# A change to a kernel

A Trainium2 kernel in raw Bass. Each change is traced through the code before it is run; then its result is given, and at the end why.

## The inputs

From the reference program:

~~~python
D_MODEL = 1024
BATCH = 1
SEQ = 512
DEPTH = 1
SSM_HEADS = 16
SSM_HEAD_DIM = 64
SSM_WIDTH = SSM_HEADS * SSM_HEAD_DIM
SSM_GROUPS = 2
SSM_STATE = 128
CONV_WIDTH = 4
CHUNK = 128
CONV_DIM = SSM_WIDTH + 2 * SSM_GROUPS * SSM_STATE
ATT_HEADS = 16
ATT_HEAD_DIM = 64
ATT_WIDTH = ATT_HEADS * ATT_HEAD_DIM
Q_BLOCK = 128
MIX_WIDTH = SSM_WIDTH + ATT_WIDTH
D_FF = 4 * D_MODEL
SPLITS = [SSM_WIDTH,
          SSM_WIDTH + CONV_DIM,
          SSM_WIDTH + CONV_DIM + SSM_HEADS,
          SSM_WIDTH + CONV_DIM + SSM_HEADS + ATT_WIDTH,
          SSM_WIDTH + CONV_DIM + SSM_HEADS + 2 * ATT_WIDTH,
          SSM_WIDTH + CONV_DIM + SSM_HEADS + 3 * ATT_WIDTH]
IN_COLS = SPLITS[-1] + ATT_HEADS
DEEPNORM_ALPHA = (2.0 * DEPTH) ** 0.25
DEEPNORM_BETA = (8.0 * DEPTH) ** -0.25
LN_EPS = 1e-5
RMS_EPS = 1e-5
CHUNK_2 = 64
N_PREV_CHUNKS = 8
BAND = N_PREV_CHUNKS + 1
D_MIX = D_MODEL
HEAD_DIM = 64
ATTN_WIDTH = D_MIX // 2
N_ATTN_HEADS = ATTN_WIDTH // HEAD_DIM
CONV_K = 3
def setup_inputs(seed=0):
    out = dict(first_inputs(seed))
    for name, value in second_inputs(seed + 1).items():
        if name != "x":
            out[name + "_2"] = value
    return out
def setup_inputs(seed=0):
    import zlib
    import numpy as np
    out = dict(_drawn_inputs(seed))
    spreads = {}
    factors = {'b_ada': 2.808,
     'conv_b': 8.0,
     'ssm_norm_w': 2.728,
     'ln1_b': 4.015,
     'ln2_b': 4.179,
     'q_norm_g_2': 8.0,
     'k_norm_g_2': 8.0,
     'rel_bias_2': 8.0}
    for name, (base, spread) in spreads.items():
        noise = np.random.default_rng([zlib.crc32(name.encode()), seed]).standard_normal(out[name].shape)
        drawn = base * np.exp(spread * noise) if base else spread * noise
        out[name] = __import__('jax').numpy.asarray(drawn.astype(out[name].dtype))
    for name, factor in factors.items():
        out[name] = (out[name] * factor).astype(out[name].dtype)
    return out
~~~

## The kernel

This version passes the check below. Parts that the changes do not touch are left out, as marked.

~~~python
from contextlib import ExitStack
import numpy as np
import concourse.bass as bass
from concourse import mybir
F32 = mybir.dt.float32
F32R = mybir.dt.float32r
ALU = mybir.AluOpType
ACT = mybir.ActivationFunctionType
AX = mybir.AxisListType.X
P = 128
S = 512
D = 1024
TB = S // P
KT = D // P
# ... lines 15 to 26 left out
QUARTERS = FF // D
# ... lines 28 to 34 left out
U_XBC = 1
# ... lines 36 to 42 left out
U_FF1 = U_WO2 + 4
QK_UNITS = tuple(range(U_QK, U_QK + 2)) + tuple(range(U_QK1, U_QK1 + 6))
FF_OPS = 11
U_QKV2 = U_FF1 + FF_OPS * QUARTERS
# ... lines 47 to 57 left out
N_FF1 = (6, 2)
N_QKV2 = N_FF1
# ... lines 60 to 68 left out
M_H, M_X1, M_N2, M_MIX = 0, 8, 24, 40
R_H, R_SSM, R_X1, R_N2, R_N3 = 0, 8, 16, 32, 48
OP_M1, OP_M2, OP_M6, OP_M5, OP_M7, OP_M3, OP_M4 = range(4, FF_OPS)
# ... lines 72 to 77 stand in the diff
S_S1, S_S3, S_S2, S_S4 = range(1, 5)
READ_M1, READ_M6, READ_M5, READ_M7, READ_M3, READ_M4, READ_M2 = range(7)
READS_Q = 12
HALVES_Q = 6
LN_ITEMS = [[(pair, 4 * half + k) for half in range(2) for pair in range(2) for k in range(4)], [(pair, k) for pair in range(2) for k in range(8)]]
XS_BANKS = (4, 5)
XBC_BANK = (1, 2, 3, 0)
# ... lines 85 to 100 left out
class Link:
    def __init__(self, eng, sem):
        self.eng, self.sem, self.n, self.extra = eng, sem, 0, 0
    def __call__(self, ins):
        self.n += 1
        ins.then_inc(self.sem, 1)
# ... lines 107 to 112 left out
def build(nc, x, c, w_ada, b_ada, w_in, conv_w, conv_b, dt_bias, a_log, d_skip, ssm_norm_w, f_bias,
# ... lines 114 to 116 left out
    with ExitStack() as ctx:
        def sb(name, shape, dt=F32):
            return ctx.enter_context(nc.sbuf_tensor(name, shape, dt))
        def sem(name):
            return ctx.enter_context(nc.semaphore(name))
        bank = [ctx.enter_context(nc.psum_tensor(f"bank{b}", [P, 512], F32)) for b in range(8)]
        raw = sb("raw", [P, 2, 2048])
        w_hi = sb("w_hi", [P, 2, 2048], F32R)
        w_lo = sb("w_lo", [P, 2, 2048], F32R)
# ... lines 126 to 159 left out
        yacc = view(10240, TB, D)
# ... lines 161 to 167 left out
        x1 = view(14336, TB, D)
        row = view(18432, 4, D)
        rl = view(0, 2, S)
        sq = view(4096, KT, S)
# ... lines 172 to 219 left out
        w_hi_made, w_lo_made, ticks = sem("w_hi_made"), sem("w_lo_made"), sem("ticks")
        evac = [sem("evac0"), sem("evac1")]
# ... lines 222 to 259 left out
        qk_sq, qk_rs, qk_made, q2_t, q2_made = sem("qk_sq"), sem("qk_rs"), sem("qk_made"), sem("q2_t"), sem("q2_made")
        rel_raw, ext_made = sem("rel_raw"), sem("ext_made")
        ext_out, rel_in, rel_made, pool_in = sem("ext_out"), sem("rel_in"), sem("rel_made"), sem("pool_in")
# ... lines 263 to 269 stand in the diff
        w_ada_v = w_ada[0].rearrange("(k p) n -> p k n", p=P)
        w_out_v = w_out[0].rearrange("(k p) n -> p k n", p=P)
        w_in2_v = w_in_2[0].rearrange("(k p) n -> p k n", p=P)
# ... lines 273 to 289 left out
        def plain(u):
            return u if u < U_QKV2 else u - FF_SKEW
        def landed_at(u):
            return 16 * (plain(u) // 2 + u % 2 + pairs_loaded(u))
        def slot_landed(u0, i, n):
# ... lines 295 to 306 stand in the diff
                order = (READ_M1, READ_M6, READ_M5, READ_M7, READ_M3, READ_M4)
            return reads_before(g) + 2 * order.index(n) + t + 1
        def reads_before(g):
            return READS_Q * g - 4 * (g // QUARTERS)
        def op_slot(buf, slot):
            return buf[1][:, 2 * slot:2 * slot + 2].rearrange("p a (b n) -> p (a b) n", n=256)
        def tile_bank(g, n):
            return n if g == 0 and n < 4 else n % 2
        def c_block(n):
            return {READ_M1: (0, 0), READ_M2: (0, 0), READ_M6: (0, 1), READ_M5: (1, 1), READ_M7: (1, 1), READ_M3: (0, 1), READ_M4: (1, 0)}[n]
# ... lines 317 to 345 left out
        def _(sp):
            def load(i, per, u0, src, k, split=True):
                if split and not (isinstance(i, int) and i * per + u0 < 3):
                    sp.wait_ge(w_lo_made, at(i, per, u0 - 1))
                sp.dma_start(raw[:, u0 % 2].rearrange("p (k n) -> p k n", k=k), src).then_inc(landed[u0 % 2], 16)
# ... lines 351 to 381 left out
            def prelude():
# ... lines 383 to 394 left out
                for half in range(2):
                    cols = slice(512 * half, 512 * half + 512)
# ... lines 397 to 402 left out
            def feed_forward(u0, g0, w1, w2, b_free):
                for i in range(QUARTERS):
# ... lines 405 to 409 left out
                    sp.wait_ge(w_lo_made, u - FF_OPS + OP_M7 + 1 if i else u0 - 1)
                    up(0)
                    sp.wait_ge(w_lo_made, u - FF_OPS + OP_M3 + 1 if i else u0)
                    up(1)
                    if i == 0:
                        for wait in b_free:
                            sp.wait_ge(*wait)
                    else:
                        sp.wait_ge(w_lo_made, u - FF_OPS + OP_M5 + 1)
                    down(b11, 0, 0, b_landed[0])
                    if i:
                        sp.wait_ge(w_lo_made, u - FF_OPS + OP_M4 + 1)
                    down(b21, 1, 0, b_landed[1])
                    for n in (2, 3):
                        sp.wait_ge(w_lo_made, u + n - 1)
                        up(n)
                    for half in range(2):
                        sp.wait_ge(w_lo_made, u + half + 3)
# ... lines 428 to 449 left out
            sp.dma_start(rel_row[0:H2], rel_bias_2[0][:, 1:NREL]).then_inc(rel_raw, 16)
# ... lines 451 to 458 left out
                    late_ada(LATE_FIRST + 2 + LATE_STEP.index(s - 1))
            for b in range(2):
                rows(0, 0, U_WO1 + 2 + b, w_out_v, 4 * b, 512)
# ... lines 462 to 468 stand in the diff
            for b in range(2):
                rows(0, 0, U_QKV2 + 4 + b, w_in2_v, 4 * b, 1024)
            for b in range(4):
# ... lines 472 to 475 left out
            for n in (READ_M2, READ_M7, READ_M3):
                pair, half = c_block(n)
                sp.wait_ge(c_read, reads(2 * QUARTERS - 1, n))
                sp.dma_start(out_v[:, 2 * pair:2 * pair + 2, 512 * half:512 * half + 512], x1[:, 2 * pair:2 * pair + 2, 512 * half:512 * half + 512])\
                    .then_inc(out_sent, 16)
            for t in range(2):
                sp.wait_ge(c_read, reads(2 * QUARTERS - 1, READ_M4, t))
                sp.dma_start(out_v[:, 2 + t, 0:512], x1[:, 2 + t, 0:512]).then_inc(out_sent, 16)
            sp.wait_ge(out_sent, 16 * (TB + 1))
        @block.gpsimd
        def _(pool):
# ... lines 487 to 517 left out
            def ln_root(turn, t):
                pool.wait_ge(ln_var, 4 * turn + t + 1)
                pool.tensor_tensor(st[:, 8 + t:9 + t], mv[:, t, 1:2], nhalf[:, 0:1], ALU.pow).then_inc(ln_rs, 1)
            def both_parts(u0, roots=()):
                pool.wait_ge(landed[u0 % 2], landed_at(u0))
                pool.wait_ge(ticks, 2 * u0 - 2)
                for part in range(4):
# ... lines 525 to 527 left out
                    cols = slice(512 * part, 512 * part + 512)
                    ins = pool.tensor_copy(w_hi[:, u0 % 2, cols], raw[:, u0 % 2, cols])
# ... lines 530 to 534 left out
                    ins = pool.tensor_tensor(w_lo[:, u0 % 2, cols], raw[:, u0 % 2, cols], w_hi[:, u0 % 2, cols].bitcast(F32), ALU.subtract)
                    ins.then_inc(lo_part if part < 3 else w_lo_made, 1)
            def lo(u0, i=0, per=0, parts=None, turn=None, root_at=2):
                pool.wait_ge(w_hi_made, at(i, per, u0 + 1))
                for part in range(4):
                    if part == root_at and turn is not None:
                        for t in range(2):
                            ln_root(turn, t)
                    cols = slice(512 * part, 512 * part + 512)
                    if part and parts:
                        last.then_inc(parts, 1)
                    last = pool.tensor_tensor(w_lo[:, u0 % 2, cols], raw[:, u0 % 2, cols], w_hi[:, u0 % 2, cols].bitcast(F32), ALU.subtract)
                last.then_inc(w_lo_made, 1)
# ... lines 548 to 558 left out
            def cum_rows(pair):
                if pair >= 2:
                    pool.wait_ge(s_mm, 2 * pair)
                for half in range(2):
                    hc, _ = k_pair(pair, half)
# ... lines 564 to 606 left out
            for part in range(4):
                if part % 2 == 0:
                    pool.wait_ge(w_hi_made, 1 + part // 2)
                cols = slice(512 * part, 512 * part + 512)
                ins = pool.tensor_tensor(w_lo[:, U_XBC % 2, cols], raw[:, U_XBC % 2, cols], w_hi[:, U_XBC % 2, cols].bitcast(F32), ALU.subtract)
# ... lines 612 to 626 left out
            def add_squares(pair):
                pool.wait_ge(square_made, pair + 1)
                if pair == 1:
                    ins = pool.tensor_tensor(square_sum, tmp[:, 0], tmp[:, 1], ALU.add)
                else:
                    pool.wait_ge(square_added, pair - 1)
                    ins = pool.tensor_tensor(square_sum, square_sum, tmp[:, pair % 2], ALU.add)
# ... lines 634 to 659 left out
            pool.memset(yacc, 0.0).then_inc(acc0, 1)
            def ff_lo(u0, i, n):
                u, src = u0 + FF_OPS * i + n, op_source(u0, n)
                pool.wait_ge(w_hi_made, u + 1)
                for part in range(4):
                    cols = slice(512 * part, 512 * part + 512)
                    if part == 3 and n == 0 and i:
                        pool.wait_ge(w_lo_made, u)
                    ins = pool.tensor_tensor(w_lo[:, u % 2, cols], src[:, cols], w_hi[:, u % 2, cols].bitcast(F32), ALU.subtract)
                    if part == 3:
                        ins.then_inc(w_lo_made, 1)
                    elif n == 0 and i:
                        ins.then_inc(c0_lo, 1)
            def unit(v):
                return v.rearrange("p (k n) -> p k n", k=4)
            def feed_forward(u0, g0, w2):
# ... lines 676 to 683 left out
                for i in range(QUARTERS):
# ... lines 685 to 695 left out
                    pool.wait_ge(w_lo_made, u + OP_M1 + 1)
# ... lines 697 to 702 left out
                    pool.dma_start(b21, t2_sum, accum_op=ALU.add).then_inc(t4_in, 16)
                    if i < QUARTERS - 1:
                        pool.wait_ge(t4_in, 16 * g + 16)
# ... lines 706 to 714 stand in the diff
            relative_tiles()
            lo(U_QKV2 + 2, parts=lo_part)
            relative_mask()
            lo(U_QKV2 + 3, parts=qkv_part)
            rms_root(2, EPS2)
            lo(U_QKV2 + 4, parts=qkv_part)
            for half in range(2):
                head_root(0, half)
            lo(U_QKV2 + 5, parts=qkv_part)
# ... lines 724 to 755 left out
        def _(act):
            link = Link(act, act_link)
            def hi(u0, i=0, per=0, late=0):
                act.wait_ge(landed[u0 % 2], landed_at(u0))
                if not (isinstance(i, int) and i * per + u0 < 3):
                    act.wait_ge(ticks, at(i, 2 * per, 2 * u0 - 2 + late))
                act.activation(w_hi[:, u0 % 2], raw[:, u0 % 2], ACT.Copy).then_inc(w_hi_made, 1)
            def turned_hi(r0, buf, k, b, scale, bias=None):
                act.wait_ge(turned, r0 + k + 1)
                if bias is None:
                    act.activation(a_hi[buf][:, k], bank[b][:], ACT.Copy, scale=scale).then_inc(a_hi_made, 1)
# ... lines 767 to 798 left out
            def read_rows(u0, s, dst, scale=None, ts=range(TB)):
                for t in ts:
                    act.wait_ge(ticks, 2 * u0 + 3 + t // 2)
                    act.activation(dst(t), bank[4 * s + t][:], ACT.Copy, scale=scale(t) if scale else 1.0).then_inc(evac[s], 1)
# ... lines 803 to 826 left out
            def att_high(pair):
                if pair == 0:
                    act.wait_ge(ticks, 2 * U_WO1)
                act.wait_ge(o_made, 2 * pair + 2)
                act.activation(a_hi[0][:, pair], att[:, pair], ACT.Copy, scale=v1[:, V_ATT + pair:V_ATT + pair + 1]).then_inc(a_hi_made, 1)
# ... lines 832 to 837 left out
            def copy_probT(h, dst):
                if h:
                    act.wait_ge(o_mm, h)
                for m, (b, n) in enumerate(zip(PT_BANKS[h // 16], (4, 4, 2))):
                    act.wait_ge(pt_t, 3 * h + m + 1)
# ... lines 843 to 849 stand in the diff
                    act.wait_ge(b_landed[n - OP_M1], 16 * g + 16)
                elif n == OP_M3:
                    act.wait_ge(landed[(u0 + 1) % 2], slot_landed(u0, i, 5))
                elif n == OP_M6 and i:
                    act.wait_ge(t2_in, t2_copied(g))
                elif n == OP_M6:
                    act.wait_ge(t2_made, 2 * (g // QUARTERS) + 2)
                else:
                    act.wait_ge({OP_M5: t1_in, OP_M7: t3_in, OP_M4: t4_in}[n], 16 * g + 16)
                act.wait_ge(ticks, 2 * u - 2)
                act.activation(w_hi[:, u % 2], op_source(u0, n), ACT.Copy).then_inc(w_hi_made, 1)
            def split_high(src, slot, ks=slice(0, 4)):
                act.activation(op_slot(a_hi, slot)[:, ks], src, ACT.Copy).then_inc(op_hi, 1)
            def feed_forward(u0, g):
# ... lines 864 to 867 left out
                for j in range(KT):
                    if j in early:
                        ff_hi(u0, g, early[j])
                    act.wait_ge(ticks, 2 * u + j + 1)
                    if j >= 2:
                        act.wait_ge(sq_made, 8 * g + j - 1)
# ... lines 874 to 877 left out
                    act.activation(sq[:, j], rl[:, j % 2], ACT.Square).then_inc(sq_made, 1)
                    if j == 3:
                        act.wait_ge(sq_made, 8 * g + 4)
                        split_high(sq[:, 0:4, 0:256], 0)
                    elif j == 6:
                        act.wait_ge(sq_made, 8 * g + 7)
                        split_high(sq[:, 4:7, 0:256], 1, slice(0, 3))
# ... lines 885 to 892 stand in the diff
                act.wait_ge(sq_made, 8 * g + 8)
                split_high(sq[:, 7:8, 0:256], 1, slice(3, 4))
                act.wait_ge(s_made, 4 * g + S_S2)
                split_high(sq[:, 0:4, 0:256], 2)
                split_high(s1_sum, 3)
                if last:
                    act.wait_ge(z_made, TB)
                    copy_product(READ_M1, OP_M1, 1.0)
                ff_hi(u0, g, OP_M6)
                split_high(sq[:, 0:4, 256:512], 0)
                ff_hi(u0, g, OP_M5)
                act.wait_ge(s_made, 4 * g + S_S4)
# ... lines 905 to 916 stand in the diff
                act.wait_ge(cleared, 2)
                for at_, src, n, side in ((V_BADA, b_ada, 48, 0), (V_CONVB, conv_b, CT, 0),
                                          (V_SSM, ssm_norm_w, KT, 0), (V_ATT, attn_norm_w, KT, 1), (V_N1, norm1_g_2, KT, 1),
# ... lines 920 to 932 left out
            def gate_rows():
                act.wait_ge(late_made, 1)
                for turn in range(2):
                    gate = mod[:, 16 + 24 * turn:24 + 24 * turn]
                    act.dma_start(gate_d[turn].rearrange("(k p) -> p k", p=P), gate,
                                  allow_slow_non_contiguous=True).then_inc(gate_out, 16)
            def gate_everywhere(turn, place):
                act.dma_start(row[:, place], bass.AP(gate_d.tensor, D * turn, [[0, P], [1, D]])).then_inc(gate_in[turn], 16)
# ... lines 941 to 944 left out
            act.activation(dt_hi, dt_raw, ACT.Copy).then_inc(dt_hi_made, 1)
# ... lines 946 to 953 left out
            def copy_xs(m):
# ... lines 955 to 958 left out
                act.activation(dst, bank[XS_BANKS[m % 2]][:], ACT.Copy).then_inc(xs_made, 1)
            def conv_silu(n):
                q = XBC_ORDER[n]
                act.wait_ge(evac[0], 4 * N_XBC[0] + n + 1)
                act.activation(xbc[:, q], xbc[:, q], ACT.Silu).then_inc(conv_act, 1)
            def read_z(d):
                for n in (2 * d, 2 * d + 1):
                    act.wait_ge(ticks, 2 * U_Z + 2 * d + 2)
# ... lines 967 to 1111 left out
            act.activation(st[:, 0:4], bank[2][:, 0:4], ACT.Copy).then_inc(y_sq, 4)
            for n in (6, 7):
                wo1_tile(n)
            hi(U_WO2 + 1)
            hi(U_WO2 + 2)
            hi(U_WO2 + 3)
            hi(U_WO2 + 4)
            for t in range(2):
                normalize(0, t)
# ... lines 1121 to 1129 stand in the diff
                if js[0] == 0:
                    normalize(1, 1, (1,))
            act.wait_ge(w_hi_made, U_QKV2 + 2)
            hi(U_QKV2 + 2)
            hi(U_QKV2 + 3)
            junk = view(10240, D)
            squares(2, x1, junk, ln_made, lambda t: 4 + t + 1)
            hi(U_QKV2 + 4)
# ... lines 1138 to 1146 left out
            act.activation(tmp[:, 1], bank[4][:], ACT.Copy).then_inc(rrow_made, 1)
# ... lines 1148 to 1153 left out
            def mix_hi(j):
                act.wait_ge(tile_made, M_MIX + j + 1)
                act.activation(a_hi[1][:, MIX_K[j]], tmp[:, 0], ACT.Copy).then_inc(a_hi_made, 1)
            def band_high(pair):
                act.wait_ge(o_made, 16 + 2 * pair + 2)
                act.activation(a_hi[1][:, pair], att2[:, pair % 2], ACT.Copy).then_inc(band_hi, 1)
# ... lines 1160 to 1191 left out
        def _(dve):
# ... lines 1193 to 1206 left out
            def maxima(h, src):
                if h:
                    dve.wait_ge(mx_made, h)
                for q in range(TB):
                    ins = dve.reduce_max(rinv[:, 0, q:q + 1], src(q), AX)
# ... lines 1212 to 1233 left out
            def half_stats(t, half, last=1):
                ins = dve.bn_stats(stat[:, 2 * t + half], x1[:, t, 512 * half:512 * half + 512])
# ... lines 1236 to 1242 left out
            def normalize_half(turn, t, half):
                dve.wait_ge(ln_rs, 4 * turn + t + 1)
                part = x1[:, t, 512 * half:512 * half + 512]
                dve.tensor_scalar(part, part, mv[:, t, 0:1], st[:, 8 + t:9 + t], ALU.subtract, ALU.mult).then_inc(xhat_last, 1)
# ... lines 1247 to 1260 left out
            def gain(turn, ts=range(TB)):
                dve.wait_ge(turned, (R_X1, R_N2)[turn] + 16)
                dve.wait_ge(rows_in, 32 * turn + 32)
                for t in ts:
                    link(dve.tensor_tensor(x1[:, t], x1[:, t], row[:, 1], ALU.mult))
                    dve.tensor_tensor(x1[:, t], x1[:, t], row[:, 2], ALU.add).then_inc(ln_made, 1)
            def wait_row(u0, p0, t, i=0, u_per=0, p_per=0):
                if t % 2 == 0:
                    dve.wait_ge(even_done, at(i, 2 * p_per, 2 * p0 + t // 2 + 1))
                else:
                    dve.wait_ge(ticks, at(i, 2 * u_per, 2 * u0 + 3 + t // 2))
            def split_low(g, n, src, slot, ks=slice(0, 4)):
                dve.wait_ge(op_hi, SPLITS_Q * g + n)
                dve.tensor_tensor(op_slot(a_lo, slot)[:, ks], src, op_slot(a_hi, slot)[:, ks].bitcast(F32), ALU.subtract).then_inc(op_lo, 1)
            def act_sums(g, ks, signalled):
                up, down = slice(0, 256), slice(256, 512)
                lower = slice(4 + ks.start, 4 + ks.stop)
                for n, dst, a, b in ((S_S1, s1_sum[:, ks], sq[:, ks, down], sq[:, lower, down]), (S_S3, sq[:, ks, down], sq[:, ks, up], sq[:, ks, down]),
                                     (S_S2, sq[:, ks, up], s1_sum[:, ks], sq[:, ks, up])):
                    ins = dve.tensor_tensor(dst, a, b, ALU.subtract)
                    if signalled:
                        ins.then_inc(s_made, 1)
                        dve.wait_ge(s_made, 4 * g + n)
                    else:
                        link(ins)
# ... lines 1286 to 1297 stand in the diff
                    if op == OP_M2 and half:
                        dve.wait_ge(w_lo_made, u)
                    dve.tensor_tensor(w_lo[:, u % 2, cols], src[:, cols], w_hi[:, u % 2, cols].bitcast(F32), ALU.subtract)                        .then_inc(w_lo_made if half else prod_lo, 1)
            def feed_forward(u0, g, add, last=None):
                i = g % QUARTERS
                u = u0 + FF_OPS * i
                even, odd = raw[:, u0 % 2], raw[:, (u0 + 1) % 2]
                final = last is not None
# ... lines 1306 to 1319 left out
                dve.wait_ge(sq_made, 8 * g + 7)
# ... lines 1321 to 1323 left out
                dve.wait_ge(sq_made, 8 * g + 8)
# ... lines 1325 to 1327 left out
                if not final:
                    read_product(u, g, READ_M1, OP_M1, add)
                split_low(g, A_S2, sq[:, 0:4, 0:256], 2)
                product_lo(u0, g, OP_M6)
                dve.wait_ge(op_lo, SPLITS_Q * g + A12B)
                dve.tensor_tensor(sq[:, 4:8, 0:256], sq[:, 4:8, 0:256], sq[:, 0:4, 0:256], ALU.add).then_inc(s_made, 1)
                if i == QUARTERS - 1 and not final:
                    read_product(u, g, READ_M2, OP_M2, add, READ_M1)
                split_low(g, A_S1, s1_sum, 3)
                if final:
# ... lines 1338 to 1352 stand in the diff
                    split_low(g, A_S3, sq[:, 0:4, 256:512], 0)
                    product_lo(u0, g, OP_M7)
                    read_product(u, g, READ_M5, OP_M5, add)
                    split_low(g, A_S4, sq[:, 4:8, 0:256], 1)
                    product_lo(u0, g, OP_M3)
                    read_product(u, g, READ_M7, OP_M7, add, READ_M5)
                    split_low(g, A22, sq[:, 4:8, 256:512], 2)
                    product_lo(u0, g, OP_M4)
                    read_product(u, g, READ_M3, OP_M3, add, READ_M6)
                    read_product(u, g, READ_M4, OP_M4, add)
            def weigh(acc, src, before, signal, middle=None, between=None, blocks=KT):
# ... lines 1364 to 1366 left out
                for k in range(1, blocks):
# ... lines 1368 to 1371 left out
                    ins = dve.scalar_tensor_tensor(acc, src(k), cact[:, k:k + 1], acc, ALU.mult, ALU.add)
                    if k < blocks - 1:
                        link(ins)
                    else:
                        ins.then_inc(signal, 1)
# ... lines 1377 to 1379 left out
            def start():
# ... lines 1381 to 1391 left out
                for k in range(KT):
                    if k == 1:
                        dve.wait_ge(xbc_half, 16)
                        dve.tensor_copy(w_hi[:, U_XBC % 2, 0:1024], raw[:, U_XBC % 2, 0:1024]).then_inc(w_hi_made, 1)
                    elif k == 3:
                        dve.wait_ge(landed[U_XBC % 2], 16)
                        dve.tensor_copy(w_hi[:, U_XBC % 2, 1024:2048], raw[:, U_XBC % 2, 1024:2048]).then_inc(w_hi_made, 1)
# ... lines 1399 to 1407 left out
            def softplus(part):
# ... lines 1409 to 1427 left out
                else:
# ... lines 1429 to 1434 left out
                    for ch in range(TB):
                        cols = slice(ch * P, ch * P + P)
# ... lines 1437 to 1440 left out
            def convolve(n):
                q = XBC_ORDER[n]
                dve.wait_ge(tap_made, n + 1)
                for lag in (1, 2, 3):
                    w = V_CONVW + (3 - lag) * CT + q
                    ins = dve.scalar_tensor_tensor(xbc[:, q, lag:], bank[XBC_BANK[n % 4]][:, 0:S - lag], v0[:, w:w + 1],
# ... lines 1447 to 1465 left out
            def ssd():
# ... lines 1467 to 1487 left out
                for ch in range(TB):
# ... lines 1489 to 1501 left out
                    if ch:
                        for g in range(2):
                            part = slice(512 * g, 512 * g + 512)
                            d = e[:, 0, 8 * g:8 * g + 8].unsqueeze(2).broadcast_to([P, 8, HD])
                            ins = dve.tensor_tensor(by_head(off[:, part]), by_head(bank[2 + g][:]), d, ALU.mult)
# ... lines 1507 to 1563 left out
            def pooling(n):
                u = cp[:, 6 + n]
                for po, place, w in ((0, 0, 2 if n == 0 else 8), (64, 1, 4 if n == 0 else 16)):
# ... lines 1567 to 1569 left out
                    ins = dve.scalar_tensor_tensor(u[h, 16:], cp[h, place, 16:], 1.0 / w, u[h, 16:], ALU.mult, ALU.subtract)
# ... lines 1571 to 1641 left out
            for t in range(TB):
                ins = dve.tensor_tensor(yacc[:, t], yacc[:, t], row[:, 0], ALU.mult)
# ... lines 1644 to 1648 left out
            for half in range(2):
                for t in range(TB):
                    part = slice(512 * half, 512 * half + 512)
                    wait_row(U_WO2 + 2 * half, P_WO2 + half, t)
                    dve.scalar_tensor_tensor(x1[:, t, part], bank[4 * half + t][:], st[:, 4 + t:5 + t], row[:, 0, part],
                                             ALU.mult, ALU.mult).then_inc(evac[half], 1)
# ... lines 1655 to 1658 left out
                    dve.wait_ge(evac[half], 4 * N_WO2[half] + t + 1)
                    dve.tensor_tensor(x1[:, t, part], x1[:, t, part], yacc[:, t, part], ALU.add).then_inc(sum_made, 1)
# ... lines 1661 to 1667 left out
            def accumulate(t, part, product, negative):
                dve.tensor_tensor(yacc[:, t, part], yacc[:, t, part], product[:], ALU.subtract if negative else ALU.add).then_inc(c_read, 1)
            def residual():
                for t in range(TB):
                    link(dve.tensor_tensor(yacc[:, t], yacc[:, t], row[:, 3], ALU.mult))
                    dve.scalar_tensor_tensor(x1[:, t], x1[:, t], ALPHA, yacc[:, t], ALU.mult, ALU.add).then_inc(z_made, 1)
            def block_of(n):
                pair, half = c_block(n)
                return slice(2 * pair, 2 * pair + 2), slice(512 * half, 512 * half + 512)
            def gate(n):
                ts, part = block_of(n)
                dve.wait_ge(c_read, reads(QUARTERS - 1, n))
                block_ = yacc[:, ts, part]
                link(dve.tensor_tensor(block_, block_, row[:, 3, part].unsqueeze(1).broadcast_to([P, 2, 512]), ALU.mult))
            def add_block(n, made):
                ts, part = block_of(n)
                dve.tensor_tensor(x1[:, ts, part], x1[:, ts, part], yacc[:, ts, part], ALU.add).then_inc(sum_made, 1)
# ... lines 1685 to 1687 left out
            def add_copied(n, op, copied):
                u = U_FF1 + FF_OPS * (QUARTERS - 1)
                dve.wait_ge(x_read, copied)
                read_product(u, QUARTERS - 1, n, op, accumulate)
            def gate_product(t, part, product, negative):
                dve.tensor_tensor(yacc[:, t, part], product[:], row[:, 3, part], ALU.mult).then_inc(c_read, 1)
            def finish(step):
                if step == 0:
                    add_copied(READ_M2, OP_M2, 2)
# ... lines 1697 to 1716 stand in the diff
                feed_forward(U_FF1, i, accumulate)
            dve.wait_ge(gate_in[1], 16)
            dve.wait_ge(ln_made, 4)
            dve.wait_ge(c_read, reads_before(QUARTERS - 1))
            residual()
            feed_forward(U_FF1, QUARTERS - 1, accumulate, finish)
# ... lines 1723 to 1726 left out
            def read_cp(n):
                dve.wait_ge(rrow_made, 1)
                dve.wait_ge(ticks, 2 * U_CP + n + 1)
# ... lines 1730 to 1798 left out
        def _(pe):
# ... lines 1800 to 1833 left out
            def row_half(u0, b, s, act_buf, kk0, first, final, wait=None, i=0, per=0, ready=None, parts=None):
                slot = (u0 + b) % 2
                if parts is None:
                    pe.wait_ge(w_lo_made, at(i, per, u0 + b + 1))
                order = [(k, t) for k in range(4) for t in range(TB)] if b == 0 else [(k, t) for t in range(TB) for k in range(4)]
                for m, (k, t) in enumerate(order):
                    kk = kk0 + k
                    if parts is not None and t == 0:
                        if k < 3:
                            pe.wait_ge(parts[0], parts[1] + k + 1)
# ... lines 1844 to 1853 left out
                    if m % 8 == 7:
                        last.then_inc(ticks, 1)
                    elif b == 1 and m % 8 == 3:
                        last.then_inc(even_done, 1)
            def row_pair(u0, s, n_use, act_buf, t0=None, i=0, per=0, uses=0, tstep=0, parts=None):
                if n_use:
                    pe.wait_ge(evac[s], at(i, 4 * uses, 4 * n_use))
                for b in range(2):
                    wait = None if t0 is None else lambda kk: at(i, tstep, t0 + kk + 1)
                    row_half(u0, b, s, act_buf, 4 * b, b == 0, b == 1, wait, i, per, parts=parts and parts[b])
            def turn_pair(turn, pair, half):
                for t in (2 * pair, 2 * pair + 1):
                    if half == 0:
                        if pair == 0:
                            pe.wait_ge(xhat_made, 4 * turn + (t if turn else 2 * t) + 1)
                        else:
                            pe.wait_ge(xhat_last, 4 * turn + t - 1)
                    elif pair == 0:
                        pe.wait_ge(xhat_made, 4 * turn + (t + 3 if turn else 2 * t + 2))
                    else:
                        pe.wait_ge(xhat_last, 4 * turn + t + 1)
                    for k in range(4 * half, 4 * half + 4):
                        last = pe.transpose(turned_item(turn, pair, k)[:, P * (t % 2):P * (t % 2) + P], x1[:, t, P * k:P * k + P], ident[:])
                        if t % 2:
                            last.then_inc(turned, 1)
            def turn_behind(turn, t0, n0, j):
                if turn == 0:
                    if j == 1:
                        pe.wait_ge(evac[1], 4 * n0[1])
                        turn_pair(turn, 1, 0)
                    elif j == 3:
                        pe.wait_ge(a_lo_made, t0 + 4)
                        turn_pair(turn, 0, 1)
# ... lines 1887 to 1893 stand in the diff
                    turn_pair(turn, 1, 0)
# ... lines 1895 to 1915 stand in the diff
                    for j in js:
                        pair, k = LN_ITEMS[0][j]
                        if n0 == 0:
# ... lines 1919 to 1921 left out
                        for n in (n0, n0 + 1):
                            w = slice(256 * k + P * (n % 2), 256 * k + P * (n % 2) + P)
                            last = three(bank[n][:, tokens(pair)], w_hi[:, u % 2, w], w_lo[:, u % 2, w],
                                         a_hi[0][:, k, tokens(pair)], a_lo[0][:, k, tokens(pair)], j == 0, j == 15)
                            if j == 15:
                                last.then_inc(ticks, 1)
# ... lines 1928 to 1937 stand in the diff
                    pe.wait_ge(a_lo_made, T_N2 + j + 1)
                    for t in (2 * pair, 2 * pair + 1):
                        a, w = slice(P * t, P * t + P), slice(512 * (k % 4), 512 * (k % 4) + 512)
                        last = three(bank[t][:], a_hi[0][:, k, a], a_lo[0][:, k, a], w_hi[:, u % 2, w], w_lo[:, u % 2, w],
                                     k == 0, k == KT - 1)
                        if pair and k == 3 and t % 2:
                            last.then_inc(ticks, 3)
                        elif pair and k == 7 and t % 2:
                            last.then_inc(ticks, 1)
# ... lines 1947 to 1949 left out
            def wo1_half(d, b):
# ... lines 1951 to 1964 left out
                last.then_inc(ticks, 1)
# ... lines 1966 to 1977 left out
            def evacuated(n0, n1):
                pe.wait_ge(evac[0], 4 * n0)
                pe.wait_ge(evac[1], 4 * n1)
# ... lines 1981 to 2190 left out
            for s in range(18):
# ... lines 2192 to 2197 left out
                elif s < 14:
                    if s < 4:
                        pe.wait_ge(evac[1], 4 * N_V[1] + s - 1)
# ... lines 2201 to 2232 left out
            def up_tile(u0, g, n):
# ... lines 2234 to 2239 left out
                for k in range(KT):
                    if n == 0 and i and k % 2 == 0:
                        if k < 6:
                            pe.wait_ge(c0_lo, 3 * (g - 1 - g // QUARTERS) + k // 2 + 1)
                        else:
                            pe.wait_ge(w_lo_made, u + 1)
# ... lines 2246 to 2258 stand in the diff
                        pe.wait_ge(relu_read, 4)
                elif op in free:
                    pe.wait_ge(c_read, reads(g, free[op]))
# ... lines 2262 to 2269 stand in the diff
                        pe.wait_ge(op_lo, SPLITS_Q * g + A12B)
                    for t in range(2):
                        a, w = slice(P * t, P * t + P), slice(512 * k, 512 * k + 512)
                        last = three(bank[b + t][:], high[:, k, a], low[:, k, a], w_hi[:, u % 2, w], w_lo[:, u % 2, w], start and k == 0, k == 3, not start)
                        if k == 3:
                            last.then_inc(ticks, 1)
# ... lines 2276 to 2282 stand in the diff
                feed_forward(U_FF1, i, 0 if i else 4)
            first_rows()
            row_pair(U_QKV2 + 2, 1, N_QKV2[1], 0, parts=((lo_part, 6), (qkv_part, 0)))
            row_pair(U_QKV2 + 4, 0, N_QKV2[0] + 1, 0, parts=((qkv_part, 3), (qkv_part, 6)))
            pe.wait_ge(evac[1], 4 * N_WO3[1])
            for t in range(TB):
                last = pe.matmul(bank[4][:, P * t:P * t + P], st[:, 4 + t:5 + t].broadcast_to([P, P]), ident[:], start=True, stop=True)
            last.then_inc(rrow_mm, 1)
            pe.wait_ge(evac[0], 4 * N_WO3[0])
            def cp_tile(n):
                column_tile(U_CP + n // 2, n % 2, 0, bank[CP_BANKS[n % 2]][:])
            def cp_part(n, k0, k1):
# ... lines 2295 to 2303 left out
                if k1 == KT:
                    last.then_inc(ticks, 1)
            def mix_rows(t):
# ... lines 2307 to 2310 left out
                if t in (2, 1):
                    last.then_inc(ticks, 1)
# ... lines 2313 to 2403 left out
~~~

## The check

Each version is built for the chip and then run in the instruction-level simulator with its race detector on. The run must end, and the outputs must be finite and agree with the reference within bounds. A version can fail by a data race, a semaphore race, a deadlock, NaN or inf, wrong values, a read of memory that it has not written, or a refusal by the build. The simulator fills memory that was never written with NaN and refuses most reads of bytes that still belong to an earlier tile. The race detector takes semaphore waits and drains, with what follows from them, as order. Queue order serves between TensorE's matmuls and transposes, except in the row-tile case below; on another engine it does not order a compute instruction's write after an earlier compute instruction's read, whatever the distance. It also counts as data races, when nothing orders them, two engines on one PSUM bank and 32-partition quadrant, reads included; two matmuls from different row tiles of one tiling mode into one bank and quadrant; and two Pool instructions in which different Q7 cores both read or both write the same 16 partitions, the cores being counted from each operand's start partition. A wait on an engine's compute instruction covers its earlier compute instructions. Most reads of SBUF or PSUM bytes last written under another tensor's name are refused, padding included.

## Change 1, to the kernel above

~~~diff
--- before.py
+++ after.py
@@ -72,6 +72,7 @@
 X_BANK, Y_BANK, W_BANK = 6, 4, 2
 PRODUCTS = ((OP_M1, X_BANK, True, 0), (OP_M2, W_BANK, True, 1), (OP_M6, X_BANK, False, 2), (OP_M5, Y_BANK, True, 3),
             (OP_M7, X_BANK, False, 0), (OP_M3, Y_BANK, False, 1), (OP_M4, X_BANK, False, 2))
+PRODUCTS_LAST = PRODUCTS[:4] + ((OP_M3, 0, True, 1), (OP_M7, X_BANK, False, 0), (OP_M4, W_BANK, True, 2))
 A11, A12A, A12B, A_S2, A_S1, A_S3, A_S4, A22 = range(1, 9)
 SPLIT_OF = {OP_M1: A11, OP_M2: A12A, OP_M6: A_S2, OP_M5: A_S1, OP_M7: A_S3, OP_M3: A_S4, OP_M4: A22}
 SPLITS_Q = 8
@@ -263,7 +264,8 @@
         m_made, m_mm, out_sent = sem("m_made"), sem("m_mm"), sem("out_sent")
         relu_read, sq_made, c_read = sem("relu_read"), sem("sq_made"), sem("c_read")
         op_hi, op_lo, s_made = sem("op_hi"), sem("op_lo"), sem("s_made")
-        prod_lo, c0_lo, x_read, z_made, qkv_part = sem("prod_lo"), sem("c0_lo"), sem("x_read"), sem("z_made"), sem("qkv_part")
+        last_lo, prod_lo, c0_lo = sem("last_lo"), sem("prod_lo"), sem("c0_lo")
+        x_read, z_made, qkv_part = sem("x_read"), sem("z_made"), sem("qkv_part")
         t1_in, t2_in, t3_in, t4_in, t2_made = sem("t1_in"), sem("t2_in"), sem("t3_in"), sem("t4_in"), sem("t2_made")
         b_landed = [sem("b11_landed"), sem("b21_landed")]
         w_in_v = w_in[0].rearrange("(k p) n -> p k n", p=P)
@@ -295,12 +297,18 @@
             return landed_at(u0 + n % 2) + 16 * (3 * i + n // 2)
         def t2_copied(g):
             return 48 * (g - g // QUARTERS)
+        def halves_made(g):
+            return HALVES_Q * g - g // QUARTERS
+        def place_of(g, op):
+            return {OP_M3: OP_M7, OP_M7: OP_M3}.get(op, op) if g == QUARTERS - 1 else op
+        def op_bank(g, op):
+            return {o: b for o, b, _, _ in (PRODUCTS_LAST if g == QUARTERS - 1 else PRODUCTS)}[op]
         def op_source(u0, n):
             even, odd = raw[:, u0 % 2], raw[:, (u0 + 1) % 2]
             return (even, odd, even, odd, b11, b21, t2_sum, b11, even, odd, b21)[n]
         def reads(g, n, t=1):
             if g == QUARTERS - 1:
-                order = (READ_M2, READ_M7, READ_M3, READ_M4)
+                order = (READ_M2, READ_M3, READ_M7, READ_M4)
             elif g == 2 * QUARTERS - 1:
                 order = (READ_M1, READ_M2, READ_M6, READ_M5, READ_M7, READ_M3, READ_M4)
             else:
@@ -462,7 +470,7 @@
             four_rows(U_WO2, w_out_v, KT, 0)
             feed_forward(U_FF1, 0, *ff_v[0], [(sum_made, 1)])
             for b in range(2):
-                sp.wait_ge(w_lo_made, U_QKV2 + b - 2)
+                sp.wait_ge(w_lo_made, U_QKV2 - 1)
                 rows(0, 0, U_QKV2 + b, w_in2_v, 4 * b, 0, split=False)
             for b in range(2, 4):
                 rows(0, 0, U_QKV2 + b, w_in2_v, 4 * (b % 2), 512)
@@ -706,9 +714,23 @@
                         pool.wait_ge(w_lo_made, u + OP_M6 + 1)
                         t2_start(i + 1)
                         t2_add(i + 1, 0)
+                if u0 == U_FF1:
+                    last_product()
                 pool.wait_ge(w_lo_made, u0 + FF_OPS * QUARTERS)
+            def last_product():
+                u, src = U_QKV2 - 1, op_source(U_FF1, OP_M4)
+                pool.wait_ge(w_hi_made, u + 1)
+                for part in range(4):
+                    if part == 2:
+                        for t in range(2):
+                            ln_root(1, t)
+                    elif part == 3:
+                        pool.wait_ge(w_lo_made, u)
+                    cols = slice(512 * part, 512 * part + 512)
+                    pool.tensor_tensor(w_lo[:, u % 2, cols], src[:, cols], w_hi[:, u % 2, cols].bitcast(F32), ALU.subtract)\
+                        .then_inc(last_lo if part < 3 else w_lo_made, 1)
             feed_forward(U_FF1, 0, ff_v[0][1])
-            lo(U_QKV2, turn=1)
+            lo(U_QKV2, parts=last_lo)
             both_parts(U_QKV2 + 1, (2, 3))
             load_row(1, ln2_g)
             load_row(2, ln2_b)
@@ -843,7 +865,7 @@
                     act.activation(dst[:, 512 * m:512 * m + n * P], bank[b][:, 0:n * P], ACT.Copy).then_inc(pt_made, 1)
             def ff_hi(u0, g, n):
                 i = g % QUARTERS
-                u = u0 + FF_OPS * i + n
+                u = u0 + FF_OPS * i + place_of(g, n)
                 if n < 4:
                     act.wait_ge(landed[(u0 + n) % 2], slot_landed(u0, i, n))
                 elif n in (OP_M1, OP_M2):
@@ -885,8 +907,8 @@
                 def copy_product(n, op, sign):
                     pair, half = c_block(n)
                     for t in range(2):
-                        act.wait_ge(ticks, 2 * (u + op) + 1 + t)
-                        act.activation(yacc[:, 2 * pair + t, 512 * half:512 * half + 512], bank[PRODUCTS[op - OP_M1][1] + t][:], ACT.Copy,
+                        act.wait_ge(ticks, 2 * (u + place_of(g, op)) + 1 + t)
+                        act.activation(yacc[:, 2 * pair + t, 512 * half:512 * half + 512], bank[op_bank(g, op) + t][:], ACT.Copy,
                                        scale=sign).then_inc(x_read, 1)
                 last = g == QUARTERS - 1
                 ff_hi(u0, g, OP_M2)
@@ -905,12 +927,17 @@
                 split_high(sq[:, 4:8, 0:256], 1)
                 if last:
                     copy_product(READ_M6, OP_M6, -1.0)
-                ff_hi(u0, g, OP_M7)
-                if last:
+                    ff_hi(u0, g, OP_M3)
+                    split_high(sq[:, 4:8, 256:512], 2)
                     copy_product(READ_M5, OP_M5, 1.0)
-                split_high(sq[:, 4:8, 256:512], 2)
-                ff_hi(u0, g, OP_M3)
-                ff_hi(u0, g, OP_M4)
+                    ff_hi(u0, g, OP_M7)
+                    ff_hi(u0, g, OP_M4)
+                    copy_product(READ_M4, OP_M7, 1.0)
+                else:
+                    ff_hi(u0, g, OP_M7)
+                    split_high(sq[:, 4:8, 256:512], 2)
+                    ff_hi(u0, g, OP_M3)
+                    ff_hi(u0, g, OP_M4)
                 if g % QUARTERS < QUARTERS - 1:
                     ff_hi(u0, g + 1, 0)
             def small_vectors():
@@ -1121,9 +1148,9 @@
             affine_items(R_X1, T_X1, lambda k: mod[:, 48 + k:49 + k], lambda k: mod[:, 56 + k:57 + k], range(16))
             for i in range(QUARTERS):
                 feed_forward(U_FF1, i)
-            hi(U_QKV2)
             for t in range(2):
                 normalize(1, t, (0,))
+            hi(U_QKV2)
             normalize(1, 0, (1,))
             for js in (range(2), range(2, 16)):
                 affine_items(R_N2, T_N2, lambda k: mod[:, 64 + k:65 + k], lambda k: mod[:, 72 + k:73 + k], js)
@@ -1286,12 +1313,12 @@
             def read_product(u, g, n, op, add, before=None):
                 pair, half = c_block(n)
                 for t in range(2):
-                    dve.wait_ge(ticks, 2 * (u + op) + 1 + t)
+                    dve.wait_ge(ticks, 2 * (u + place_of(g, op)) + 1 + t)
                     if before is not None:
                         dve.wait_ge(c_read, reads(g, before, t))
-                    add(2 * pair + t, slice(512 * half, 512 * half + 512), bank[PRODUCTS[op - OP_M1][1] + t], n in (READ_M6, READ_M7))
+                    add(2 * pair + t, slice(512 * half, 512 * half + 512), bank[op_bank(g, op) + t], n in (READ_M6, READ_M7))
             def product_lo(u0, g, op):
-                u, src = u0 + FF_OPS * (g % QUARTERS) + op, op_source(u0, op)
+                u, src = u0 + FF_OPS * (g % QUARTERS) + place_of(g, op), op_source(u0, op)
                 dve.wait_ge(w_hi_made, u + 1)
                 for half in range(2):
                     cols = slice(1024 * half, 1024 * half + 1024)
@@ -1338,15 +1365,14 @@
                     split_low(g, A_S3, sq[:, 0:4, 256:512], 0)
                     product_lo(u0, g, OP_M5)
                     last(0)
-                    product_lo(u0, g, OP_M7)
-                    last(1)
                     split_low(g, A_S4, sq[:, 4:8, 0:256], 1)
                     product_lo(u0, g, OP_M3)
-                    dve.wait_ge(x_read, 6)
+                    last(1)
+                    split_low(g, A22, sq[:, 4:8, 256:512], 2)
+                    product_lo(u0, g, OP_M7)
+                    last(2)
                     read_product(u, g, READ_M7, OP_M7, add)
-                    split_low(g, A22, sq[:, 4:8, 256:512], 2)
-                    product_lo(u0, g, OP_M4)
-                    last(2)
+                    last(3)
                 else:
                     product_lo(u0, g, OP_M5)
                     read_product(u, g, READ_M6, OP_M6, add)
@@ -1697,20 +1723,28 @@
                     gate(READ_M2)
                 elif step == 1:
                     add_block(READ_M2, 9)
-                else:
-                    add_copied(READ_M3, OP_M3, 4)
-                    gate(READ_M3)
+                elif step == 2:
+                    ts, part = block_of(READ_M3)
+                    dve.wait_ge(x_read, 6)
+                    for t in (0, 1):
+                        ins = dve.tensor_tensor(yacc[:, t, part], yacc[:, t, part], bank[Y_BANK + t][:], ALU.add)
+                    link(ins)
+                    link(dve.tensor_tensor(yacc[:, ts, part], yacc[:, ts, part], row[:, 3, part].unsqueeze(1).broadcast_to([P, 2, 512]), ALU.mult))
+                    link(dve.tensor_tensor(x1[:, ts, part], x1[:, ts, part], yacc[:, ts, part], ALU.add))
+                    read_product(U_FF1 + FF_OPS * (QUARTERS - 1), QUARTERS - 1, READ_M3, OP_M3, gate_product)
+                    dve.wait_ge(c_read, reads(QUARTERS - 1, READ_M3))
                     add_block(READ_M3, 10)
-                    read_product(U_FF1 + FF_OPS * (QUARTERS - 1), QUARTERS - 1, READ_M4, OP_M4, gate_product)
                     shift(1, 0)
                     shift(1, 1)
+                else:
                     gate(READ_M7)
                     split_item(0, M_N2, lambda k: mod[:, 64 + k:65 + k])
                     split_item(1, M_N2, lambda k: mod[:, 64 + k:65 + k])
                     add_block(READ_M7, 11)
                     split_item(2, M_N2, lambda k: mod[:, 64 + k:65 + k])
                     split_item(3, M_N2, lambda k: mod[:, 64 + k:65 + k])
-                    dve.wait_ge(c_read, reads(QUARTERS - 1, READ_M4))
+                    add_copied(READ_M4, OP_M4, 8)
+                    gate(READ_M4)
                     add_block(READ_M4, 12)
             gain(0, (0, 1))
             for i in range(QUARTERS - 1):
@@ -1887,7 +1921,8 @@
                     elif j == 7:
                         turn_pair(turn, 1, 1)
                 elif j == 1:
-                    pe.wait_ge(c_read, reads_before(QUARTERS))
+                    pe.wait_ge(c_read, reads(QUARTERS - 1, READ_M7))
+                    pe.wait_ge(x_read, 8)
                     turn_pair(turn, 0, 1)
                 elif j == 6:
                     pe.wait_ge(a_lo_made, t0 + 4)
@@ -1895,21 +1930,17 @@
                 elif j == 9:
                     pe.wait_ge(a_lo_made, t0 + 8)
                     turn_pair(turn, 1, 1)
-            def first_turned(turn, n0):
-                if turn == 0:
-                    pe.wait_ge(evac[1], 4 * n0[1] - 2)
-                else:
-                    pe.wait_ge(c_read, reads(QUARTERS - 1, READ_M3))
-                turn_pair(turn, 0, 0)
-                if turn == 0:
-                    pe.wait_ge(evac[0], 4 * n0[0])
+            def first_turned(n0):
+                pe.wait_ge(evac[1], 4 * n0[1] - 2)
+                turn_pair(0, 0, 0)
+                pe.wait_ge(evac[0], 4 * n0[0])
             def wait_part(u0, turn, part):
                 if part < 3:
                     pe.wait_ge(lo_part, 3 * turn + part + 1)
                 else:
                     pe.wait_ge(w_lo_made, u0 + 1)
             def first_columns():
-                first_turned(0, N_FF1)
+                first_turned(N_FF1)
                 pe.wait_ge(w_lo_made, U_FF1 + 1)
                 for n0, js in ((0, range(8)), (2, range(4)), (0, range(8, 16)), (2, range(4, 16))):
                     u = U_FF1 + n0 // 2
@@ -1928,10 +1959,11 @@
                         if n0 == 0:
                             turn_behind(0, T_X1, N_FF1, j)
             def first_rows():
-                first_turned(1, N_QKV2)
                 for j, (pair, k) in enumerate(LN_ITEMS[1]):
                     u = U_QKV2 + k // 4
-                    if j == 0:
+                    if pair == 0 and k < 3:
+                        pe.wait_ge(last_lo, k + 4)
+                    elif pair == 0 and k == 3:
                         pe.wait_ge(w_lo_made, u + 1)
                     elif k >= 4 and pair == 0:
                         wait_part(u, 1, k - 4)
@@ -2246,13 +2278,19 @@
                     last = column_step(u, n % 2, 0, bank[tile_bank(g, n)][:], k)
                 last.then_inc(ticks, 1)
             def product(u0, g, op, b, start, slot):
-                u = u0 + FF_OPS * (g % QUARTERS) + op
+                place = place_of(g, op)
+                u = u0 + FF_OPS * (g % QUARTERS) + place
                 i = g % QUARTERS
+                final = g == QUARTERS - 1
                 free = {OP_M6: READ_M1, OP_M7: READ_M6, OP_M3: READ_M5, OP_M4: READ_M7}
                 if op == OP_M1:
                     pe.wait_ge(c_read, reads_before(g))
-                elif g == QUARTERS - 1 and op in (OP_M6, OP_M7, OP_M3):
-                    pe.wait_ge(x_read, {OP_M6: 2, OP_M7: 4, OP_M3: 6}[op])
+                elif final and op in (OP_M6, OP_M7):
+                    pe.wait_ge(x_read, {OP_M6: 2, OP_M7: 4}[op])
+                elif final and op == OP_M3:
+                    pe.wait_ge(sq_made, 8 * g + 8)
+                elif final and op == OP_M4:
+                    pe.wait_ge(c_read, reads(g, READ_M2))
                 elif op == OP_M2:
                     start = i == 0
                     if g == 0:
@@ -2262,8 +2300,14 @@
                 pe.wait_ge(op_lo, SPLITS_Q * g + SPLIT_OF[op])
                 high, low = op_slot(a_hi, slot), op_slot(a_lo, slot)
                 for k in range(4):
-                    if op != OP_M1 and k == 0:
-                        pe.wait_ge(prod_lo, HALVES_Q * g + op - OP_M1)
+                    if final and op == OP_M4:
+                        if k == 3:
+                            turn_pair(1, 0, 0)
+                            pe.wait_ge(w_lo_made, u + 1)
+                        else:
+                            pe.wait_ge(last_lo, k + 1)
+                    elif op != OP_M1 and k == 0:
+                        pe.wait_ge(prod_lo, halves_made(g) + place - OP_M1)
                     elif k in (0, 2):
                         pe.wait_ge(w_lo_made, u + 1)
                     if op == OP_M2 and k == 3:
@@ -2276,7 +2320,7 @@
             def feed_forward(u0, g, first):
                 for n in range(first, KT):
                     up_tile(u0, g, n)
-                for op, b, start, slot in PRODUCTS:
+                for op, b, start, slot in PRODUCTS_LAST if g == QUARTERS - 1 else PRODUCTS:
                     product(u0, g, op, b, start, slot)
             first_columns()
             for i in range(QUARTERS):
~~~

### Trace

1. Hunks in order.
- `PRODUCTS_LAST`: in the last quarter of the first feed-forward, OP_M3 goes to banks 0/1 with a fresh start, OP_M7 follows in X (6/7), and OP_M4 goes to W (2/3) with a fresh start.
- New semaphore `last_lo`.
- Helpers `halves_made`, `place_of`, `op_bank`; new order in `reads`.
- SP: both first QKV2 loads wait `w_lo_made >= U_QKV2 - 1`.
- Pool: `last_product` makes the low part of OP_M4 and does `ln_root(1, t)`; `lo(U_QKV2, parts=last_lo)`.
- ACT: `ff_hi` and `copy_product` use places and `op_bank`; in the last quarter M3 comes before M7, with a new `copy_product(READ_M4, OP_M7, 1.0)` reading X. Two `normalize` calls move ahead of `hi(U_QKV2)`.
- DVE: `read_product` and `product_lo` use places; the final branch is reordered; `finish` has four steps.
- PE: `turn_behind`, `first_turned` and `first_rows` change; `product` gets new waits; `turn_pair(1, 0, 0)` moves inside OP_M4.

2. Places. OP_M1..OP_M4 are M1=4, M2=5, M6=6, M5=7, M7=8, M3=9, M4=10. With QUARTERS=4 (D_FF = 4*D_MODEL), g=3 gives `place_of` M3=8, M7=9. The last unit is U_FF1+33+10 = U_QKV2-1. PE order is M1, M2, M6, M5, M3, M7, M4, so places run 4 to 10 and ticks stay in step. ACT high copies run M6, M5, M3, M7, M4 and DVE low parts M6, M5, M3, M7: the same order. `act.wait_ge(ticks, 2 * u - 2)` at u means unit u-2 is done, which frees slot u%2. This closes.

3. `prod_lo`. Are the counts right once M4 leaves DVE? At g=3, `halves_made` is 18, M3 waits 18+8-4 = 22, the fourth after M2, M6, M5; M7 waits 23, the fifth. At g=4, 24-1 = 23 is the start; at g=7, 42-1 = 41. These agree with five increments in that quarter.

4. `last_lo`. `last_product` increments at parts 0, 1, 2, giving 3. `lo(U_QKV2, parts=last_lo)` adds three more, giving 6. PE waits 1, 2, 3 in M4 and k+4 = 4, 5, 6 in `first_rows`. One engine increments it. For `w_lo_made`, Pool part 3 waits `w_lo_made >= U_QKV2-1`, which is DVE's increment for M7, so the two increments are ordered.

5. SP reload of raw. The source of M7 is `even` and of M3 is `odd`; the later is M7, unit U_QKV2-2, finished at `w_lo_made` U_QKV2-1. The new wait is exactly that value, and the low part follows the high copy. Closed.

6. Operand slots. A22 now enters slot 2 before M7's high copy. Slot 2 held A_S2, read by M6 (place 6). `ff_hi(u0, g, OP_M3)` at place 8 waits ticks for place 6, and the split follows it on ACT. Split counts stay S3=6, S4=7, A22=8 on both engines.

7. Does the algebra still hold? Before, Y held M5+M3 for block (0,1), and X held M1+M6+M7+M4 for block (1,0). Now block (0,1) gets the copied -(M1+M6), plus Y (M5), gated and added to `x1`, then M3 alone from bank 0 through `gate_product`, then `add_block`. Block (1,0) gets the copied X (M1+M6+M7), then W (M4) by `add_copied`. The sums match. The last argument of `three` becomes False for M3 and M4; its body is left out, so nothing is concluded from it.

8. Banks for the new starts. M3 in banks 0/1 waits `sq_made, 8 * g + 8`, after the last up tile was read and squared. M4 in banks 2/3 waits `c_read, reads(g, READ_M2)`, after DVE read M2. M7 waits x_read 4, after ACT's copy of M6 from X. M5's Y banks are read by ACT for x_read 5 and 6, and DVE waits `x_read, 6` before `bank[Y_BANK + t]`. So on Y the two engines are ordered.

9. Can a cycle form around M4? PE needs `last_lo` 3; Pool part 2 needs `ln_var` 5 and 6; those come from DVE after the block (0,1) sum, which needs M3 and x_read 6. Neither depends on M4. PE then does `turn_pair(1, 0, 0)` after `xhat_made`, from ACT's `normalize`, which comes after `copy_product(READ_M4, OP_M7, 1.0)`; that needs only M7's ticks. The bodies of `shift` and `normalize` are left out; no cycle shows in the printed lines.

10. X after M7. Who reads banks 6/7? ACT: `copy_product(READ_M4, OP_M7, 1.0)`, t=0 then t=1, each after `act.wait_ge(ticks, 2 * (u + place_of(g, op)) + 1 + t)`, incrementing x_read to 7 and 8. DVE: `read_product(u, g, READ_M7, OP_M7, add)`, whose wait is `dve.wait_ge(ticks, 2 * (u + place_of(g, op)) + 1 + t)` with `before` None. Both engines are released by the same tick, u+9, and read the same bank on all 128 partitions. Is there an order?

11. From ACT to DVE: before this read DVE has waited only `x_read, 6` (in step 2 of `finish`). The wait for 8 is in `add_copied(READ_M4, OP_M4, 8)`, inside `last(3)`, after the read. `product_lo(u0, g, OP_M7)` waits for the high copy of M7, earlier on ACT. If the omitted `shift` waits for Pool's root, Pool had seen the high copy of M4, which ACT also issues before the copy of X. A wait on that covers nothing later on ACT.

12. From DVE to ACT: `copy_product` waits on ticks alone. The ACT calls before it, `ff_hi` for M7 and M4, wait on ticks, `t3_in` and `t4_in`. PE's M7 had no reason to wait for DVE's later read. So no path runs this way either. The removed `dve.wait_ge(x_read, 6)` ordered only ACT's copy of Y before the block (1,1) addition; nothing replaces it for X.

13. The Trainium skill's PSUM page says ScalarE read against VectorE read on one bank and quadrant raises `PSUM_COLLISION` and spoils data, reads included. The check counts it as a data race. In time DVE may arrive late, after the long step 2, but lateness is not a wait. The PE reuse of X is guarded: `turn_behind` waits both `reads(QUARTERS - 1, READ_M7)` and `x_read, 8`; that orders PE after both readers, not the readers with each other.

14. Remaining places. `first_rows` writes banks 0/1 after M3 was read: `xhat_made` follows the pair 0 sums, which follow `c_read` for M3. Banks 2/3 are used for pair 1, whose items need the M4 block first. No other fault shows.

15. Weighing: counts, slots, algebra and progress hold in the printed lines. The unordered ACT and DVE reads of banks 6 and 7 after M7 do not close, and they exist on every schedule as a missing order. The forecast is a data race on a PSUM bank; the residual doubt is an omitted helper or a detector that sees only accesses close in time.

Verdict before the run: it fails with a data race (chance of passing: 12 in 100).

### Result

The version failed with a data race.

~~~text
PsumBankConflict: PSUM bank conflict (core 0): DVE READ(bank6) and the earlier Activation READ(bank6) both use PSUM bank 6, partitions 0-31, and nothing orders them: the earlier instruction is Activation instruction #567 and engine DVE is only synchronized with Activation instructions through #566.
Prior Instruction I-2304 : ACT Activation wait:S[ticks]>=147 out=[dt.float32@arena_set+12288:[[22528, 128], [1, 512]]] in=[dt.float32@bank6_set:[[512, 128], [1, 512]], 0, 1, 0] func=ActivationFunctionType.Copy  update:S[x_read]++1
Current Instruction I-4534 : DVE TensorTensor wait:S[ticks]>=147 out=[dt.float32@arena_set+12800:[[22528, 128], [1, 512]]] in=[dt.float32@arena_set+12800:[[22528, 128], [1, 512]], dt.float32@bank6_set:[[512, 128], [1, 512]]] op=AluOpType.subtract  update:S[c_read]++1
~~~

## Trying a fix

Steps 10 to 12 found this. I-2304 is ACT's `copy_product(READ_M4, OP_M7, 1.0)` and I-4534 DVE's `read_product(u, g, READ_M7, OP_M7, add)`, both released on bank 6 by `ticks` 147. DVE must wait for `x_read` 8 before its two reads.

~~~diff
--- before.py
+++ after.py
@@ -1372,4 +1372,5 @@
                     product_lo(u0, g, OP_M7)
                     last(2)
+                    dve.wait_ge(x_read, 8)
                     read_product(u, g, READ_M7, OP_M7, add)
                     last(3)
~~~

ACT's reads of banks 6 and 7 raise `x_read` to 7 and 8, so the new wait orders both before DVE's reads. Those copies need M7's ticks and the M4 high copy, neither of which needs DVE beyond its M7 low part, already issued, so no cycle appears. No count changes. The remaining risk is a second fault in left-out bodies, such as `shift`, `normalize` or `turned_item`, hidden by the first message. Chance of passing: 83 in 100.

The patched version passed the check.

The pass confirms that the wait before DVE's read of X gives the missing order and brings no deadlock; the patched version was not run on a chip. It cures the fault and keeps the whole change. The cause's "DVE must wait for `x_read` 8 before its two reads" asks too much: bank 6 needs 7, and 8 is for bank 7. That gives up the overlap of DVE on bank 6 with ACT on bank 7.

## Why change 1 failed

Two engines on one PSUM bank and quadrant need an order between them, reads included; this comes from the check's text. The Trainium skill's PSUM page reports the same on trn2, so a chip would be harmed whenever the reads overlap; whether they do here is not run. Before the change ACT's last copy was M5 from Y, so DVE alone read X after M7.

The trace in hindsight. Steps 10 to 12 decided it. Step 10 has one loose number: "the same tick, u+9" names the unit; the tick is 2*(u+9)+1+t, and 147 at t=0 gives u=64.

The other counts recompute: `halves_made` 18, then 22, 23 and 41; on DVE `x_read` 6 before the read and 8 only in `add_copied`. The failure settles step 15's doubt about the detector. The pass of the patched version also supports steps 8, 9 and 14, parts of which rested on left-out bodies such as `shift` and `normalize`. Step 11's remark on `shift` was conditional. No second fault showed.

To carry over. When a change makes a second engine use a PSUM bank and quadrant, for a read or a write, look for waits that order the two accesses, directly or through another engine; a shared wait on the producer's semaphore does not order two readers.
